# A change to a kernel

A Trainium2 kernel in Tile for eight cores. Each change is traced through the code before it is run; then its result is given, and at the end why.

## The inputs

From the reference program:

~~~python
D_MODEL = 1024
BATCH = 1
SEQ = 512
DEPTH = 1
GRID_W = 64
N_META = 16
NA_HEADS = 8
NA_HEAD_DIM = 64
NA_WIN_ROWS = 8
NA_WIN_COLS = 16
DIFF_HEADS = 4
DIFF_HEAD_DIM = 64
NA_WIDTH = NA_HEADS * NA_HEAD_DIM
DIFF_WIDTH = DIFF_HEADS * 2 * DIFF_HEAD_DIM
N_BRANCH = 2
IN_SPLITS = (NA_WIDTH, NA_WIDTH, NA_WIDTH, DIFF_WIDTH, DIFF_WIDTH, DIFF_WIDTH, D_MODEL, D_MODEL)
IN_COLS = sum(IN_SPLITS)
D_FF = -(-(8 * D_MODEL) // (3 * 256)) * 256
Q_BLOCK = 128
ROPE_THETA = 10000.0
NORM_EPS = 1e-6
SUBLN_EPS = 1e-5
kernel_name = "hybrid_natten_diffattn_gated_block"
_drawn_inputs = setup_float32
def setup_float32(seed: int = 0) -> dict:
    key = jax.random.key(0)
    ks = jax.random.split(key, 20)
    f32 = jnp.float32
    def nrm(k, shape, scale):
        return jax.random.normal(k, shape, f32) * scale
    return {
        "x": nrm(ks[0], (BATCH, SEQ, D_MODEL), 1.0),
        "meta_tokens": nrm(ks[1], (N_META, D_MODEL), 1.0),
        "mix_norm": 1.0 + nrm(ks[2], (DEPTH, D_MODEL), 0.02),
        "w_in": nrm(ks[3], (DEPTH, D_MODEL, IN_COLS), D_MODEL ** -0.5),
        "na_rpb": nrm(ks[4], (DEPTH, NA_HEADS, 2 * NA_WIN_ROWS - 1, 2 * NA_WIN_COLS - 1), 0.1),
        "lambda_q1": nrm(ks[5], (DEPTH, DIFF_HEAD_DIM), 0.1),
        "lambda_k1": nrm(ks[6], (DEPTH, DIFF_HEAD_DIM), 0.1),
        "lambda_q2": nrm(ks[7], (DEPTH, DIFF_HEAD_DIM), 0.1),
        "lambda_k2": nrm(ks[8], (DEPTH, DIFF_HEAD_DIM), 0.1),
        "diff_subln": 1.0 + nrm(ks[9], (DEPTH, 2 * DIFF_HEAD_DIM), 0.02),
        "w_na_out": nrm(ks[10], (DEPTH, NA_WIDTH, D_MODEL), NA_WIDTH ** -0.5),
        "w_diff_out": nrm(ks[11], (DEPTH, DIFF_WIDTH, D_MODEL), DIFF_WIDTH ** -0.5),
        "w_o": nrm(ks[12], (DEPTH, D_MODEL, D_MODEL), D_MODEL ** -0.5),
        "ffn_norm": 1.0 + nrm(ks[13], (DEPTH, D_MODEL), 0.02),
        "w_gate": nrm(ks[14], (DEPTH, D_MODEL, D_FF), D_MODEL ** -0.5),
        "w_up": nrm(ks[15], (DEPTH, D_MODEL, D_FF), D_MODEL ** -0.5),
        "w_down": nrm(ks[16], (DEPTH, D_FF, D_MODEL), D_FF ** -0.5),
        "final_norm": 1.0 + nrm(ks[17], (D_MODEL,), 0.02),
    }
def setup_float32(seed=0):
    import zlib
    import numpy as np
    out = dict(_drawn_inputs(seed))
    spreads = {}
    factors = {'mix_norm': 3.299,
     'na_rpb': 8.0,
     'lambda_q1': 8.0,
     'lambda_k2': 3.286,
     'diff_subln': 5.661,
     'ffn_norm': 3.968,
     'final_norm': 2.868}
    for name, (base, spread) in spreads.items():
        noise = np.random.default_rng([zlib.crc32(name.encode()), seed]).standard_normal(out[name].shape)
        drawn = base * np.exp(spread * noise) if base else spread * noise
        out[name] = __import__('jax').numpy.asarray(drawn.astype(out[name].dtype))
    for name, factor in factors.items():
        out[name] = (out[name] * factor).astype(out[name].dtype)
    return out
def setup_inputs():
    return {k: jnp.asarray(v).astype(jnp.bfloat16) for k, v in setup_float32(0).items()}
~~~

## The kernel

This version passes the check below.

~~~python
import numpy as np
import ml_dtypes
import concourse.bass as bass
from concourse import mybir
BF = mybir.dt.bfloat16
FH = mybir.dt.float16
F32 = mybir.dt.float32
OP = mybir.AluOpType
AF = mybir.ActivationFunctionType
AX = mybir.AxisListType
COMPUTE = {mybir.EngineType.PE, mybir.EngineType.Activation, mybir.EngineType.DVE, mybir.EngineType.Pool, mybir.EngineType.SP}
GROUPS = [list(range(8))]
ALL = ("core_a", "core_b", "hbm")
PARTS = [(0, 16), (16, 32), (48, 16)]
BAND = [0, 1, 3, 4]
ORDER = """
hv1:D pk0:P0 hv2:D hv0:D hv3:D pq0:P1 hv4:D hv5:G prm:P0 pk1:P hv6:D rbv:D hv7:D rlm:D pcol:P1 c16:D pmk:P2 rc:A pq1:P c16m:D uvk:D c16q:D pdk:P0
uvq:D pe0:P3 kD:D pdq:P0 pe1:P qD:A sd01:P1 kN:D sd00:P0 bias2:G vm:P2 md01:D qN:D ed01:A v2:P1 bias0:G md00:D cvm:A sd10:P1 cv2:A lamA:D v3:P0
ed00:A bias1:G md10:D lamE:A v1:P3 cv3:A lamB:D ed10:A vx:G rd00:D rd01:D sd11:P0 np0:D cv1:A v0:P2 rd10:D md11:D np1:A pgs:P1 nd0:D cv0:A pmn:P0
g0a:P3 gall:A ed11:A kNm:D td0:P1 sn2:P2 rd11:D cd0:A nd1:D sn3:P1 mn2:D td1:P0 mn3:D en2:A sn0:P0 cd1:A nn2:D sn1:P2 mn0:D en3:A g0b:P mn1:D en0:A
po:P1 nn3:D en1:A nn0:D tn3:P0 osq:A nn1:D tn2:P2 cn3:A g0c:P cn2:D od:A pss:P0 tn0:P2 rs:D tn1:P1 pow:G cn0:D g0d:P cn1:A g1a:P0 dg2:D gt0:D pon:P2
th0:A prb:P1 maN0:D g1b:P rg0:G maD:D maN1:A g1c:P ra:G g1d:P gt1:D pd0:P3 napG:G napD:D th1:A pd1:P1 m20:D pn0:P2 rg1:G pn1:P0 m10:D mm0:D m11:D
pxa:P1 m21:D mm1:D pxb:P
"""
WARM = "0"
KIND = [0, 1, 1, 2]
def input_shard_spec():
    return {
        "x": (None, ALL, None),
        "na_rpb": (None, ALL, None, None),
        "w_gate": (None, None, ALL),
        "w_up": (None, None, ALL),
        "w_down": (None, ALL, None),
    }
def _consts():
    half = 32
    inv = 10000.0 ** (-np.arange(half, dtype=np.float64) / half)
    grid = 16 + np.arange(512).reshape(8, 8, 8).transpose(1, 0, 2).reshape(512)
    pos = np.concatenate([grid, np.arange(16)])
    ang = pos[None, :] * inv[:, None]
    c = np.concatenate([np.cos(ang)] * 4, 0)
    s = np.concatenate([np.sin(ang), -np.sin(ang)] * 2, 0)
    kk = np.stack([c, s], 1)
    eye = np.eye(128)
    perm = np.zeros((128, 128))
    perm[np.arange(128), np.arange(128) ^ 32] = 1.0
    tabh = np.concatenate([eye, perm], 1).astype(np.float16)
    ropek = kk.reshape(128, 1056).astype(np.float16)
    p = 127 - np.arange(128)
    qq = 8 * (p // 64) + p % 8
    m = np.zeros((128, 2, 3, 32))
    for y, (j, b) in enumerate([(0, 0), (1, 8), (3, 32)]):
        qc = 16 * j + qq
        cs = np.clip(qc - 8, 0, 48)
        kc = b + np.arange(32)
        ok = (kc[None, :] >= cs[:, None]) & (kc[None, :] < cs[:, None] + 16)
        m[:, 0, y] = ok
        m[:, 1, y] = np.where(ok, 0.0, -1e30)
    tabb = np.concatenate([eye, eye[::-1], m.reshape(128, 192), np.kron(np.eye(32), np.ones((4, 4)))], 1).astype(ml_dtypes.bfloat16)
    return tabh, ropek, tabb
def kernel(tc, ins, outs):
    nc = tc.nc
    tabh_np, ropek_np, tabb_np = _consts()
    tabh_d = nc.inline_tensor(tabh_np, name="tabh")
    ropek_d = nc.inline_tensor(ropek_np, name="ropek")
    tabb_d = nc.inline_tensor(tabb_np, name="tabb")
    x = ins["x"][0]
    w_in = ins["w_in"][0].rearrange("(k p) c -> p k c", p=128)
    def kp(ap):
        return ap.rearrange("(k p) c -> p k c", p=128)
    with tc.sbuf_pool(name="main", bufs=1) as P, tc.tile_pool(name="scr", bufs=1, space=bass.MemoryType.DRAM) as D:
        hg = [P.tile([128, 4, 8, 64], FH, name=f"hg{h}") for h in range(2)]
        rb = P.tile([128, 8, 64], FH, name="rb")
        rg = [P.tile([128, 8, 64], FH, name=f"rg{i}") for i in range(2)]
        ra = P.tile([128, 8, 64], FH, name="ra")
        xh = [P.tile([128, 8, 8, T], FH, name=f"xh{p}") for p, (o, T) in enumerate(PARTS)]
        r2 = P.tile([128, 8, 64], FH, name="r2")
        yr = [P.tile([128, 8, 8, T], BF, name=f"yr{p}") for p, (o, T) in enumerate(PARTS)]
        oa = [P.tile([4 * T, 8, 256], BF, name=f"oa{p}") for p, (o, T) in enumerate(PARTS)]
        identt = P.tile([128, 128], BF, name="ident_s")
        tabb = P.tile([128, 448], BF, name="tabb_s")
        xl = P.tile([64, 1024], BF, name="xl")
        xm = P.tile([16, 1024], BF, name="xm")
        gv = P.tile([17, 128], BF, name="gv")
        z = P.tile([16, 64], BF, name="z")
        zd = D.tile([16, 64], BF, name="zd")
        tabh = P.tile([128, 256], FH, name="tabh_s")
        ropek = P.tile([128, 2, 528], FH, name="ropek_s")
        wn = P.tile([128, 8, 128], BF, name="wn")
        wk = P.tile([128, 8, 128], BF, name="wk")
        wq = P.tile([128, 8, 128], BF, name="wq")
        wv = P.tile([128, 8, 192], BF, name="wv")
        wga = P.tile([128, 8, 256], BF, name="wga")
        bz = P.tile([128, 8, 64], BF, name="bz")
        lamv = P.tile([128, 4, 64], BF, name="lamv")
        wna = P.tile([128, 4, 1024], BF, name="wna")
        wdf = P.tile([128, 4, 1024], BF, name="wdf")
        wo = P.tile([128, 8, 1024], BF, name="wo")
        wg = P.tile([128, 8, 352], BF, name="wg")
        wu = P.tile([128, 8, 352], BF, name="wu")
        wd = P.tile([128, 3, 1024], BF, name="wd")
        nc.gpsimd.memset(identt[:], 1.0)
        nc.gpsimd.affine_select(identt[:], identt[:], [[1, 128]], OP.is_equal, 0.0, base=0, channel_multiplier=-1)
        nc.scalar.dma_start(out=xl[:], in_=x)
        nc.scalar.dma_start(out=gv[0:8], in_=ins["mix_norm"][0].rearrange("(k p) -> k p", p=128))
        nc.scalar.dma_start(out=xm[:], in_=ins["meta_tokens"][:, :])
        dum = P.tile([128, 1], F32, name="dum")
        nc.vector.memset(dum[:], 0.0)
        nc.scalar.activation(dum[:], dum[:], AF.Exp)
        pid = nc.sync.partition_id()
        hd = (pid // 2) * 128
        nc.gpsimd.memset(z[:], 0.0)
        nc.gpsimd.dma_start(out=z[0:15, 16:47], in_=ins["na_rpb"][0, 0])
        nc.sync.dma_start(out=wk[:], in_=w_in[:, :, bass.ds(hd + 2048, 128)])
        nc.sync.dma_start(out=wq[:], in_=w_in[:, :, bass.ds(hd + 1536, 128)])
        nc.sync.dma_start(out=zd[:], in_=z[:])
        zap = zd[:]
        grow = P.tile([128, 256], BF, name="grow")
        def late_loads():
            nc.sync.dma_start(out=ropek[:].rearrange("p a t -> p (a t)"), in_=ropek_d[:, :])
            nc.sync.dma_start(out=tabh[:], in_=tabh_d[:, :])
            nc.sync.dma_start(out=wn[:, :, 0:64], in_=w_in[:, :, bass.ds(pid * 64, 64)])
            nc.sync.dma_start(out=wn[:, :, 64:128], in_=w_in[:, :, bass.ds(pid * 64 + 512, 64)])
            nc.sync.dma_start(out=wv[:, :, 64:192], in_=w_in[:, :, bass.ds(hd + 2560, 128)])
            nc.sync.dma_start(out=wv[:, :, 0:64], in_=w_in[:, :, bass.ds(pid * 64 + 1024, 64)])
            nc.sync.dma_start(out=tabb[:], in_=tabb_d[:, 128:576])
            for a in range(2):
                src = bass.AP(tensor=zap.tensor, offset=zap.offset + 8 * a, ap=[[64, 8], [1, 8], [1, 512]])
                nc.sync.dma_start(out=bz[64 * a:64 * a + 64].rearrange("p a b -> p (a b)"), in_=src)
            nc.sync.dma_start(out=wga[:], in_=w_in[:, :, bass.ds(pid * 256 + 3072, 256)])
            for i, n in enumerate(["lambda_q1", "lambda_q2", "lambda_k1", "lambda_k2"]):
                nc.sync.dma_start(out=lamv[:, i, :], in_=ins[n][0:1, :].to_broadcast([128, 64]))
            nc.sync.dma_start(out=gv[16:17], in_=ins["diff_subln"][0:1, :])
            nc.sync.dma_start(out=gv[8:16], in_=ins["ffn_norm"][0].rearrange("(k p) -> k p", p=128))
            nc.sync.dma_start(out=wdf[:], in_=kp(ins["w_diff_out"][0]))
            nc.sync.dma_start(out=wna[:], in_=kp(ins["w_na_out"][0]))
            nc.sync.dma_start(out=wo[:, 0:8:2], in_=kp(ins["w_o"][0])[:, 0:8:2])
            nc.sync.dma_start(out=wo[:, 1:8:2], in_=kp(ins["w_o"][0])[:, 1:8:2])
            nc.sync.dma_start(out=wg[:, 0:4], in_=kp(ins["w_gate"][0])[:, 0:4])
        def loads_after_attention():
            nc.sync.dma_start(out=wg[:, 4:8], in_=kp(ins["w_gate"][0])[:, 4:8])
        def loads_after_gate1():
            nc.sync.dma_start(out=wu[:], in_=kp(ins["w_up"][0]))
        def loads_after_merge():
            nc.sync.dma_start(out=wd[:, 0:2], in_=kp(ins["w_down"][0][0:256]))
            nc.sync.dma_start(out=wd[0:96, 2], in_=ins["w_down"][0][256:352])
            fn = ins["final_norm"][0:1024]
            nc.sync.dma_start(out=grow[:], in_=bass.AP(tensor=fn.tensor, offset=fn.offset, ap=[[0, 32], [256, 4], [1, 256]]))
        identb = identt[:]
        flip = tabb[:, 0:128]
        mask = tabb[:, 128:320].rearrange("p (a y c) -> p a y c", a=2, y=3)
        identh = tabh[:, 0:128]
        permh = tabh[:, 128:256]
        mhalf = P.tile([128, 2], F32, name="mhalf")
        nc.vector.memset(mhalf[:], -0.5)
        onesb = P.tile([128, 512], BF, name="onesb")
        nc.vector.memset(onesb[:], 1.0)
        onesh = P.tile([128, 128], FH, name="onesh")
        nc.vector.memset(onesh[:], 1.0)
        pn = [P.tile([128, 384], FH, name=f"pn{t}") for t in range(4)]
        pa = [P.tile([128, 640], FH, name=f"pa{t}") for t in range(2)]
        vxt = [P.tile([128, 64], FH, name=f"vxt{j}") for j in range(2)]
        vtm = P.tile([128, 192], FH, name="vtm")
        nc.gpsimd.memset(vtm[:], 0.0)
        for t in range(4):
            o = 64 * (BAND[t] % 2)
            if o:
                nc.gpsimd.memset(pn[t][:, 0:o], 0.0)
                nc.gpsimd.memset(vxt[t - 1][:], 0.0)
            nc.gpsimd.memset(pn[t][:, 272 + o:384], 0.0)
        for t in range(2):
            nc.gpsimd.memset(pa[t][:, 528:640], 0.0)
        va = P.tile([128, 4, 192], FH, name="va")
        mg = [P.tile([128, 8, 64], FH, name=f"mg{i}") for i in range(2)]
        ma = P.tile([128, 8, 64], FH, name="ma")
        hl = P.tile([128, 8, 64], FH, name="hl")
        hm = P.tile([128, 8, 16], FH, name="hm")
        qN = P.tile([64, 512], FH, name="qN")
        kN = P.tile([64, 528], FH, name="kN")
        qD = P.tile([128, 256], FH, name="qD")
        kD = P.tile([128, 528], FH, name="kD")
        xT = P.tile([128, 8, 64], BF, name="xT")
        x1 = [P.tile([128, 8, T], BF, name=f"x1{p}") for p, (o, T) in enumerate(PARTS)]
        xg = [P.tile([128, 8, T], FH, name=f"xg{p}") for p, (o, T) in enumerate(PARTS)]
        rall = P.tile([64, 2], F32, name="rall")
        nc.vector.memset(rall[:], 1.0)
        nlam = P.tile([128, 1], F32, name="nlam")
        gall = P.tile([128, 17], F32, name="gall")
        gmix = P.tile([128, 8], FH, name="gmix")
        fold = P.tile([128, 128], F32, name="fold")
        shared = [hg[0], hg[1], rb, ra, rg[0], rg[1], r2] + xh + yr + oa
        with tc.collective(replica_groups=GROUPS, sems=17, shared_outs=[t[:] for t in shared]) as cc:
            def flat(ap):
                n = len(ap.shape)
                return ap if n == 3 else ap.rearrange("p s a f -> p s (a f)")
            def gather(i, dst, src, pat="R p f -> S p R f"):
                inc = cc.remote_dma_broadcast_einops(dst, src, remote_sem=cc.sems[i], repeat=pat)
                cc.wait_inc(cc.sems[i], inc, acquire=[dst])
            def a2a(i, dst, src):
                inc = cc.remote_dma_broadcast_einops(flat(dst), flat(src), remote_sem=cc.sems[i], rearrange="R P S F -> S P R F")
                cc.wait_inc(cc.sems[i], inc, acquire=[dst])
            with tc.manual_schedule(engines=COMPUTE), tc.psum_pool(name="ps1", bufs=4) as PS, tc.sbuf_pool(name="w1", bufs=2) as W:
                warm = PS.tile([128, 512], F32, tag="sd1", name="warm", bufs=1)
                def dummy(n, w=512):
                    for i in range(n):
                        nc.tensor.matmul(warm[:, 0:w], onesb[:, 0:128], onesb[:, 0:w], start=True, stop=True)
                vpar = nc.vector.partition_id() % 2
                dummy(4)
                dummy(2, 128)
                pgm = PS.tile([128, 8], BF, tag="mm0", name="pgm", bufs=1)
                nc.tensor.transpose(pgm[:], gv[0:8, :], identb[0:8, 0:8])
                nc.vector.tensor_copy(gmix[:], pgm[:])
                tp = PS.tile([128, 8, 64], BF, tag="mm1", name="tp", bufs=1)
                for k in range(8):
                    nc.tensor.transpose(tp[:, k, :], xl[:, 128 * k:128 * k + 128], identb[0:64, 0:64])
                dummy(4)
                for h in range(2):
                    sl = slice(4 * h, 4 * h + 4)
                    nc.vector.tensor_tensor(hl[:, sl], tp[:, sl], gmix[:, sl].unsqueeze(2).to_broadcast([128, 4, 64]), OP.mult)
                    gather(h, hg[h][:], hl[:, sl], "R p k f -> S p k R f")
                junk = W.tile([64, 1024], BF, tag="junk", name="junk")
                nc.scalar.activation(junk[:], xl[:], AF.Square, accum_out=rall[:, 0:1])
                dgl = W.tile([64, 80], FH, tag="dg", name="dgl")
                rl = P.tile([128, 80], FH, name="rl")
                prl = PS.tile([128, 64], F32, tag="mm2", name="prl", bufs=1)
                rm = rl[:, 64:80]
                def row_rms(n, i, lo, hi, pr):
                    r = rall[0:n, i:i + 1]
                    nc.vector.tensor_scalar(r, r, 1.0 / 1024, 1e-6, OP.mult, OP.add)
                    nc.gpsimd.tensor_tensor(r, r, mhalf[0:n, 0:1], OP.pow)
                    nc.vector.tensor_scalar(dgl[0:n, lo:hi], identb[0:n, 0:n], r, None, OP.mult)
                    nc.tensor.matmul(pr[:], onesh[0:n, :], dgl[0:n, lo:hi], start=True, stop=True)
                    nc.vector.tensor_copy(rl[:, lo:hi], pr[:])
                row_rms(64, 0, 0, 64, prl)
                gather(2, rb[:], rl[:, 0:64])
                nc.vector.tensor_copy(ropek[0:1, 0, 0:1], rl[0:1, 0:1])
                late_loads()
                dummy(4)
                ppar = nc.tensor.partition_id() % 2
                tpm = PS.tile([128, 8, 16], BF, tag="mm3", name="tpm", bufs=1)
                for k in range(8):
                    nc.tensor.transpose(tpm[:, k, :], xm[:, 128 * k:128 * k + 128], identb[0:16, 0:16])
                nc.vector.tensor_tensor(hm[:], tpm[:], gmix[:].unsqueeze(2).to_broadcast([128, 8, 16]), OP.mult)
                junk2 = W.tile([16, 1024], BF, tag="junk", name="junk2")
                nc.scalar.activation(junk2[:], xm[:], AF.Square, accum_out=rall[0:16, 1:2])
                r = rall[0:16, 1:2]
                nc.vector.tensor_scalar(r, r, 1.0 / 1024, 1e-6, OP.mult, OP.add)
                nc.gpsimd.tensor_tensor(r, r, mhalf[0:16, 0:1], OP.pow)
                nc.vector.tensor_scalar(dgl[0:16, 64:80], identb[0:16, 0:16], r, None, OP.mult)
                nc.scalar.copy(xT[:], tp[:])
                hv = P.tile([128, 8, 512], FH, name="hv")
                rbv = P.tile([128, 512], FH, name="rbv")
                def blocks(ap):
                    return ap.rearrange("p r (b c) -> p b r c", c=8)
                def hs(k):
                    return blocks(hg[k // 4][:, k % 4])
                bt = P.tile([128, 3, 4, 8, 8], BF, name="bt")
                def bias(y, eng):
                    o = [16, 8, 0][y]
                    bv = bt[:, y].rearrange("p b r c -> p r b c")
                    mv = [mask[:, i, y].rearrange("p (b c) -> p b c", b=4).unsqueeze(1).to_broadcast([128, 8, 4, 8]) for i in range(2)]
                    eng.tensor_tensor(bv, bz[:, :, o:o + 32].rearrange("p r (b c) -> p r b c", b=4), mv[0], OP.mult)
                    eng.tensor_tensor(bv, bv, mv[1], OP.add)
                rbf = rbv[:]
                rbq = rbv[:].rearrange("p (g c) -> p g c", c=8)
                e0 = identb[:, 0:1]
                st = {}
                ops = {}
                rc = W.tile([128, 8], F32, tag="rc", name="rc")
                c16 = W.tile([128, 528], FH, tag="c16", name="c16")
                uvk = W.tile([128, 2, 528], FH, tag="uvk", name="uvk")
                c16q = W.tile([128, 256], FH, tag="c16q", name="c16q")
                uvq = W.tile([128, 2, 256], FH, tag="uvq", name="uvq")
                ptn = P.tile([128, 4, 3, 128], FH, name="ptn")
                ptd = P.tile([128, 5, 2, 128], FH, name="ptd")
                osq = W.tile([128, 256], BF, tag="osq", name="osq")
                od = W.tile([128, 256], F32, tag="od", name="od")
                rs = W.tile([128, 2], F32, tag="rs", name="rs")
                dg2 = W.tile([128, 2, 128], FH, tag="dg2", name="dg2")
                lprod = W.tile([128, 2, 64], F32, tag="lp", name="lprod")
                lsum = W.tile([128, 2], F32, tag="ls", name="lsum")
                def b4(ap, c=8):
                    return ap.rearrange("p (b r c) -> p b r c", b=8, c=c)
                def op(f):
                    ops[f.__name__] = f
                    return f
                def copy(e, out, in_, scale=None):
                    if scale is None:
                        (nc.scalar.copy if e == "A" else nc.vector.tensor_copy)(out, in_)
                    elif e == "A":
                        nc.scalar.activation(out, in_, AF.Copy, scale=scale)
                    else:
                        nc.vector.tensor_scalar(out, in_, scale, None, OP.mult)
                def psum(shape, dtype, name, tag="mm"):
                    st[name] = PS.tile(shape, dtype, tag=tag + st.get("slot", "0"), name=name, bufs=1)
                    return st[name]
                def small(name):
                    return W.tile([128, 1], F32, tag=name, name=name, bufs=8)
                for k in range(8):
                    ops[f"hv{k}"] = lambda e, k=k: (nc.gpsimd if e == "G" else nc.vector).tensor_copy(b4(hv[:, k]), hs(k))
                ops["prm"] = lambda e: nc.tensor.matmul(psum([128, 16], F32, "prm", "sd")[:], onesh[0:16, :], dgl[0:16, 64:80], start=True, stop=True)
                ops["rlm"] = lambda e: copy(e, rm, st["prm"][:])
                ops["rbv"] = lambda e: (nc.gpsimd if e == "G" else nc.vector).tensor_copy(b4(rbv[:]), blocks(rb[:]))
                @op
                def lamA(e):
                    nc.vector.tensor_tensor(lprod[:], lamv[:, 0:2, :], lamv[:, 2:4, :], OP.mult)
                    nc.vector.reduce_sum(lsum[:], lprod[:], axis=AX.X)
                ops["lamE"] = lambda e: nc.scalar.activation(lsum[:], lsum[:], AF.Exp)
                @op
                def lamB(e):
                    nc.vector.tensor_tensor(nlam[:], lsum[:, 1:2], lsum[:, 0:1], OP.subtract)
                    nc.vector.tensor_scalar(nlam[:], nlam[:], -0.2, None, OP.add)
                def proj(out, w, lo, hi):
                    for k in range(lo, hi):
                        nc.tensor.matmul(out, w[:, k, :], hs(k), start=k == 0, stop=k == 7)
                def meta(out, w):
                    for k in range(8):
                        nc.tensor.matmul(out, w[:, k, :], hm[:, k, :], start=k == 0, stop=k == 7)
                ops["pe0"] = lambda e: proj(psum([128, 512], F32, "pe")[:], wn, 0, 4)
                ops["pe1"] = lambda e: proj(st["pe"][:], wn, 4, 8)
                ops["pmn"] = lambda e: meta(psum([128, 16], F32, "pmn")[:], wn)
                ops["pk0"] = lambda e: proj(psum([128, 512], F32, "pk")[:], wk, 0, 4)
                ops["pk1"] = lambda e: proj(st["pk"][:], wk, 4, 8)
                ops["pmk"] = lambda e: meta(psum([128, 16], F32, "pmk")[:], wk)
                @op
                def pcol(e):
                    t = psum([128, 8], F32, "pcol", "sd")
                    for i in range(0, 8, 2):
                        nc.tensor.matmul(t[:, i:i + 1], rbv[:, 64 * i:64 * i + 128], e0, start=True, stop=True)
                    nc.tensor.matmul(t[0:16, 7:8], rm, e0, start=True, stop=True)
                @op
                def rc_(e):
                    copy(e, rc[:, 0:7:2], st["pcol"][:, 0:7:2])
                    copy(e, rc[0:16, 7:8], st["pcol"][0:16, 7:8])
                ops["rc"] = rc_
                ops["qN"] = lambda e: nc.vector.scalar_tensor_tensor(qN[:], st["pe"][0:64], 0.125, rbf[0:64], OP.mult, OP.mult)
                ops["kN"] = lambda e: nc.vector.tensor_tensor(kN[:, 0:512], st["pe"][64:128], rbf[64:128], OP.mult)
                ops["kNm"] = lambda e: nc.vector.tensor_tensor(kN[:, 512:528], st["pmn"][64:128], rm[64:128], OP.mult)
                for y in range(3):
                    ops[f"bias{y}"] = lambda e, y=y: bias(y, nc.vector if e == "D" else nc.gpsimd)
                ops["c16"] = lambda e: nc.vector.tensor_tensor(c16[:, 0:512], st["pk"][:], rbf, OP.mult)
                ops["c16m"] = lambda e: nc.vector.tensor_tensor(c16[:, 512:528], st["pmk"][:], rm, OP.mult)
                ops["uvk"] = lambda e: nc.vector.tensor_tensor(uvk[:], ropek[:], c16[:].unsqueeze(1).to_broadcast([128, 2, 528]), OP.mult)
                @op
                def pdk(e):
                    t = psum([128, 1024], F32, "pdk", "sd")
                    for i, m in enumerate((identh, permh)):
                        nc.tensor.matmul(t[:, 0:512], m, uvk[:, i, 0:512], start=i == 0, stop=i == 1)
                    for i, m in enumerate((identh, permh)):
                        nc.tensor.matmul(t[:, 512:528], m, uvk[:, i, 512:528], start=i == 0, stop=i == 1)
                ops["kD"] = lambda e: copy(e, kD[:], st["pdk"][:, 0:528])
                def pq(t, lo, hi):
                    for k in range(lo, hi):
                        nc.tensor.matmul(t[:], wq[:, k, :], hs(k)[:, :, :, bass.ds(ppar * 4, 4)], start=k == 0, stop=k == 7)
                ops["pq0"] = lambda e: pq(psum([128, 256], F32, "pq"), 0, 4)
                ops["pq1"] = lambda e: pq(st["pq"], 4, 8)
                ops["c16q"] = lambda e: nc.vector.scalar_tensor_tensor(c16q[:].rearrange("p (g c) -> p g c", c=4), st["pq"][:].rearrange("p (g c) -> p g c", c=4), 0.125, rbq[:, :, bass.ds(vpar * 4, 4)], OP.mult, OP.mult)
                ops["uvq"] = lambda e: nc.vector.tensor_tensor(uvq[:].rearrange("p a (g c) -> p a g c", c=4), ropek[:, :, 0:512].rearrange("p a (g c) -> p a g c", c=8)[:, :, :, bass.ds(vpar * 4, 4)], c16q[:].rearrange("p (g c) -> p g c", c=4).unsqueeze(1).to_broadcast([128, 2, 64, 4]), OP.mult)
                @op
                def pdq(e):
                    t = psum([128, 256], F32, "pdq")
                    for i, m in enumerate((identh, permh)):
                        nc.tensor.matmul(t[:], m, uvq[:, i, :], start=i == 0, stop=i == 1)
                ops["qD"] = lambda e: copy(e, qD[:], st["pdq"][:])
                def sn(j):
                    s = psum([128, 272], F32, f"sn{j}")
                    lhs = qN[:, 128 * j:128 * j + 128]
                    nc.tensor.matmul(s[:, 0:256], lhs, kN[:, 64 * BAND[j]:64 * BAND[j] + 256], start=True, stop=False)
                    nc.tensor.matmul(s[:, 0:256], flip, bt[:, KIND[j]].rearrange("p b r c -> p (b r c)"), start=False, stop=True)
                    nc.tensor.matmul(s[:, 256:272], lhs, kN[:, 512:528], start=True, stop=True)
                def rowmax(n, w):
                    nm = st["m" + n] = small("nm")
                    nc.vector.tensor_reduce(nm[:], st["s" + n][:, 0:w], AX.X, OP.max, negate=True)
                def pnv(j):
                    o = 64 * (BAND[j] % 2)
                    return pn[j][:, o:o + 272]
                def expo(n, w, p):
                    sm = st["z" + n] = small("sm")
                    nc.scalar.activation(p, st["s" + n][:, 0:w], AF.Exp, bias=st["m" + n][:], accum_out=sm[:])
                def nn(j):
                    sm = st[f"zn{j}"]
                    nc.vector.reciprocal(sm[:], sm[:])
                    nc.vector.tensor_scalar(pnv(j), pnv(j), sm[:], None, OP.mult)
                def tn(j):
                    t = psum([128, 3, 128], FH, f"tn{j}")
                    for kb in range(3):
                        nc.tensor.transpose(t[:, kb, :], pn[j][:, 128 * kb:128 * kb + 128], identh)
                for j in range(4):
                    ops[f"sn{j}"] = lambda e, j=j: sn(j)
                    ops[f"mn{j}"] = lambda e, j=j: rowmax(f"n{j}", 272)
                    ops[f"en{j}"] = lambda e, j=j: expo(f"n{j}", 272, pnv(j))
                    ops[f"nn{j}"] = lambda e, j=j: nn(j)
                    ops[f"tn{j}"] = lambda e, j=j: tn(j)
                    ops[f"cn{j}"] = lambda e, j=j: copy(e, ptn[:, j], st[f"tn{j}"][:])
                def sd(t, c):
                    lo = 64 * c
                    s = psum([128, 1024], F32, f"sd{t}{c}", "sd")
                    qs = qD[lo:lo + 64, 128 * t:128 * t + 128]
                    nc.tensor.matmul(s[:, 0:512], qs, kD[lo:lo + 64, 0:512], start=True, stop=True)
                    nc.tensor.matmul(s[:, 512:528], qs, kD[lo:lo + 64, 512:528], start=True, stop=True)
                def ed(t, c):
                    p = st["p", t, c] = W.tile([128, 528], FH, tag=f"pc{c}", name="pc")
                    expo(f"d{t}{c}", 528, p[:])
                def rd(t, c):
                    s = st[f"zd{t}{c}"]
                    nc.vector.reciprocal(s[:], s[:])
                    if c:
                        nc.vector.tensor_tensor(s[:], s[:], nlam[:], OP.mult)
                def np_(t, e):
                    p0 = st["p", t, 0]
                    copy(e, p0[:], p0[:], st[f"zd{t}0"][:])
                def nd(t):
                    nc.vector.scalar_tensor_tensor(pa[t][:, 0:528], st["p", t, 1][:], st[f"zd{t}1"][:], st["p", t, 0][:], OP.mult, OP.add)
                def td(t):
                    tpp = psum([128, 5, 128], FH, f"td{t}", "sd")
                    for kb in range(5):
                        nc.tensor.transpose(tpp[:, kb, :], pa[t][:, 128 * kb:128 * kb + 128], identh)
                for t in range(2):
                    for c in range(2):
                        ops[f"sd{t}{c}"] = lambda e, t=t, c=c: sd(t, c)
                        ops[f"md{t}{c}"] = lambda e, t=t, c=c: rowmax(f"d{t}{c}", 528)
                        ops[f"ed{t}{c}"] = lambda e, t=t, c=c: ed(t, c)
                        ops[f"rd{t}{c}"] = lambda e, t=t, c=c: rd(t, c)
                    ops[f"np{t}"] = lambda e, t=t: np_(t, nc.vector if e == "D" else nc.gpsimd)
                    ops[f"nd{t}"] = lambda e, t=t: nd(t)
                    ops[f"td{t}"] = lambda e, t=t: td(t)
                    ops[f"cd{t}"] = lambda e, t=t: copy(e, ptd[:, :, t, :], st[f"td{t}"][:])
                def ht(k, i):
                    return hv[:, k, 64 * i:64 * i + 128]
                def v(i):
                    t = psum([128, 192], F32, f"v{i}")
                    for k in range(8):
                        nc.tensor.matmul(t[:], ht(k, 2 * i), wv[:, k, :], start=k == 0, stop=k == 7)
                for i in range(4):
                    ops[f"v{i}"] = lambda e, i=i: v(i)
                    ops[f"cv{i}"] = lambda e, i=i: copy(e, va[:, i, :], st[f"v{i}"][:], rc[:, 2 * i:2 * i + 1])
                @op
                def vm(e):
                    t = psum([16, 192], F32, "vm")
                    for k in range(8):
                        nc.tensor.matmul(t[:], hm[:, k, :], wv[:, k, :], start=k == 0, stop=k == 7)
                ops["cvm"] = lambda e: copy(e, vtm[0:16, :], st["vm"][:], rc[0:16, 7:8])
                @op
                def vx(e):
                    for j in range(2):
                        nc.gpsimd.tensor_copy(vxt[j][0:64, :], va[0:64, 2 + j, 0:64])
                        nc.gpsimd.tensor_copy(vxt[j][64:80, :], vtm[0:16, 0:64])
                ops["pgs"] = lambda e: nc.tensor.transpose(psum([128, 17], BF, "pgs")[:], gv[:], identb[0:17, 0:17])
                ops["gall"] = lambda e: copy(e, gall[:], st["pgs"][:])
                @op
                def po(e):
                    t = psum([128, 256], F32, "po")
                    for kb in range(5):
                        nc.tensor.matmul(t[:], va[:, kb, 64:192] if kb < 4 else vtm[:, 64:192], ptd[:, kb].rearrange("p t q -> p (t q)"), start=kb == 0, stop=kb == 4)
                ops["osq"] = lambda e: nc.scalar.activation(osq[:], st["po"][:], AF.Square)
                ops["od"] = lambda e: copy(e, od[:], st["po"][:], gall[:, 16:17])
                @op
                def pss(e):
                    t = psum([128, 2], F32, "pss")
                    for i in range(2):
                        nc.tensor.matmul(t[:, i:i + 1], osq[:, 128 * i:128 * i + 128], onesb[:, 0:1], start=True, stop=True)
                ops["rs"] = lambda e: nc.vector.tensor_scalar(rs[:], st["pss"][:], 1.0 / 128, 1e-5, OP.mult, OP.add)
                ops["pow"] = lambda e: nc.gpsimd.tensor_tensor(rs[:], rs[:], mhalf[:], OP.pow)
                ops["dg2"] = lambda e: [nc.vector.tensor_scalar(dg2[:, i, :], identh, rs[:, i:i + 1], 0.8, OP.mult, OP.mult) for i in range(2)]
                ops["prb"] = lambda e: nc.tensor.matmul(psum([128, 256], F32, "prb")[:], onesh[:], dg2[:].rearrange("p a b -> p (a b)"), start=True, stop=True)
                ops["maD"] = lambda e: nc.vector.tensor_tensor(ma[:, :, 0:32].rearrange("p s (b c) -> p b s c", c=4), od[:].rearrange("p (b s c) -> p b s c", b=8, c=4),
                                                               st["prb"][:].rearrange("p (b s c) -> p b s c", b=8, c=4), OP.mult)
                @op
                def pon(e):
                    t = psum([64, 8, 64], F32, "pon")
                    for j in range(4):
                        for kb in range(3):
                            odd = BAND[j] % 2
                            lhs = va[:, BAND[j] // 2 + kb, 0:64] if kb < 2 else vxt[j - 1][:] if odd else vtm[:, 0:64]
                            nc.tensor.matmul(t[:, 2 * j:2 * j + 2].rearrange("p s c -> p (s c)"), lhs, ptn[:, j, kb, :], start=kb == 0, stop=kb == 2)
                for u in range(2):
                    ops[f"maN{u}"] = lambda e, u=u: copy(e, ma[64 * u:64 * u + 64, :, 32:64].rearrange("p s (b c) -> p b s c", c=4),
                                                         st["pon"][:].rearrange("p b (s c) -> p b s c", c=8)[:, :, :, 4 * u:4 * u + 4])
                def ra_(e):
                    a2a(3, ra[:], ma[:])
                    nc.gpsimd.tensor_copy(fold[:], tabb[:, 320:448])
                    nc.gpsimd.tensor_copy(wg[0:1, 4, 0:1], ma[0:1, 7, 63:64])
                    loads_after_attention()
                ops["ra"] = ra_
                for i in range(2):
                    for n in range(4):
                        ops[f"g{i}{'abcd'[n]}"] = lambda e, i=i, n=n: proj((psum([128, 512], F32, f"g{i}") if n == 0 else st[f"g{i}"])[:], wga[:, :, 128 * i:128 * i + 128], 2 * n, 2 * n + 2)
                def gt(i):
                    t = st["gt", i] = W.tile([128, 512], F32, tag="gt", name="gt")
                    nc.vector.tensor_tensor(t[:], st[f"g{i}"][:], rbf, OP.mult)
                def th(i):
                    for u in range(2):
                        nc.scalar.activation(mg[i][:, :, 32 * u:32 * u + 32].rearrange("p s (b c) -> p b s c", c=4),
                                             st["gt", i][:].rearrange("p (b s c) -> p b s c", b=8, c=8)[:, :, :, 4 * u:4 * u + 4], AF.Tanh, scale=0.5)
                def rg_(i):
                    a2a(4 + i, rg[i][:], mg[i][:])
                    if i == 1:
                        nc.gpsimd.tensor_copy(wu[0:1, 0, 0:1], mg[1][0:1, 7, 63:64])
                        loads_after_gate1()
                for i in range(2):
                    ops[f"gt{i}"] = lambda e, i=i: gt(i)
                    ops[f"th{i}"] = lambda e, i=i: th(i)
                    ops[f"rg{i}"] = lambda e, i=i: rg_(i)
                nap = P.tile([128, 4, 64], FH, name="nap")
                m2, m1, mm = [[W.tile([128, 4, 64], d, tag=f"{n}{g}", name=f"{n}{g}") for g in range(2)] for n, d in (("mb", F32), ("mc", F32), ("mm", BF))]
                def nap_(u, eng):
                    for e in range(2):
                        eng(nap[64 * e:64 * e + 64, :, 32 * u:32 * u + 32], ra[64 * u:64 * u + 64, e::2, 32:64])
                ops["napD"] = lambda e: nap_(0, nc.vector.tensor_copy)
                ops["napG"] = lambda e: nap_(1, nc.gpsimd.tensor_copy)
                def pdf(g):
                    t = psum([128, 4, 64], F32, f"pd{g}")
                    for d in range(4):
                        for k in range(4):
                            c = 256 * d + 128 * g
                            nc.tensor.matmul(t[:, d, :], wdf[:, k, c:c + 128], ra[:, 2 * k:2 * k + 2, 0:32], start=k == 0, stop=k == 3)
                def pna(g):
                    t = psum([128, 4, 64], F32, f"pn{g}")
                    for d in range(4):
                        for k in range(4):
                            c = 256 * d + 128 * g
                            nc.tensor.matmul(t[:, d, :], wna[:, k, c:c + 128], nap[:, k, :], start=k == 0, stop=k == 3)
                for g in range(2):
                    ops[f"pd{g}"] = lambda e, g=g: pdf(g)
                    ops[f"pn{g}"] = lambda e, g=g: pna(g)
                    ops[f"m2{g}"] = lambda e, g=g: nc.vector.scalar_tensor_tensor(m2[g][:], rg[g][:, 4:8], 1.0, st[f"pd{g}"][:], OP.add, OP.mult)
                    ops[f"m1{g}"] = lambda e, g=g: nc.vector.scalar_tensor_tensor(m1[g][:], rg[g][:, 0:4], 1.0, st[f"pn{g}"][:], OP.add, OP.mult)
                    ops[f"mm{g}"] = lambda e, g=g: nc.vector.tensor_tensor(mm[g][:], m1[g][:], m2[g][:], OP.add)
                def px(kg):
                    t = psum([128, 8, 64], F32, "px", "sd") if kg == 0 else st["px"]
                    for d in range(8):
                        for k in range(4):
                            nc.tensor.matmul(t[:, d, :], wo[:, 2 * k + kg, 128 * d:128 * d + 128], mm[kg][:, k, :].rearrange("p (h b c) -> p b h c", h=2, c=4),
                                             start=kg == 0 and k == 0 and d == 0, stop=kg == 1 and k == 3 and d == 7, skip_group_check=True)
                ops["pxa"] = lambda e: px(0)
                ops["pxb"] = lambda e: px(1)
                for step in ORDER.split():
                    name, e = step.split(":")
                    st["slot"] = e[1:]
                    ops[name](e[0])
                px = st["px"]
                warm = PS.tile([128, 512], F32, tag="sd" + WARM, name="warm2", bufs=1)
                dummy(6)
                xsq = W.tile([128, 8, 64], BF, tag="xsq", name="xsq")
                def x_new(p):
                    o, T = PARTS[p]
                    nc.vector.scalar_tensor_tensor(x1[p][:], px[:, :, o:o + T], 0.5, xT[:, :, o:o + T], OP.mult, OP.add)
                    nc.scalar.activation(xsq[:, :, o:o + T], x1[p][:], AF.Square)
                def x_gain(p):
                    nc.vector.tensor_tensor(xg[p][:], x1[p][:], gall[:, 8:16].unsqueeze(2).to_broadcast([128, 8, PARTS[p][1]]), OP.mult)
                x_new(0)
                x_gain(0)
                gather(6, xh[0][:], xg[0][:], "R p k f -> S p R k f")
                x_new(1)
                x_new(2)
                x_gain(1)
                gather(7, xh[1][:], xg[1][:], "R p k f -> S p R k f")
                pr = PS.tile([64, 1], F32, tag="mm0", name="pr", bufs=1)
                for k in range(8):
                    nc.tensor.matmul(pr[:], xsq[:, k, :], onesb[:, 0:1], start=k == 0, stop=k == 7)
                rx = W.tile([64, 1], F32, tag="rx", name="rx")
                nc.vector.tensor_scalar(rx[:], pr[:], 1.0 / 1024, 1e-6, OP.mult, OP.add)
                nc.gpsimd.tensor_tensor(rx[:], rx[:], mhalf[0:64, 0:1], OP.pow)
                x_gain(2)
                dg3 = P.tile([64, 64], FH, name="dg3")
                nc.vector.tensor_scalar(dg3[:], identh[0:64, 0:64], rx[:], None, OP.mult)
            with tc.psum_pool(name="ps3", bufs=3, reuse_waits="tile") as PS, tc.sbuf_pool(name="w3", bufs=2) as W:
                act, un, red = {}, {}, {}
                def mm(p, f):
                    o, T = PARTS[p]
                    m = 128 if f < 2 else 96
                    if f == 0:
                        act[p] = W.tile([128, 3, 8 * T], BF, tag=f"act{p}", name="act", bufs=1)
                    pgu = PS.tile([128, 2, 8, T], F32, tag="pg", name="pgu")
                    for i, w in enumerate((wg, wu)):
                        for k in range(8):
                            nc.tensor.matmul(pgu[:m, i], w[:, k, 128 * f:128 * f + m], xh[p][:, :, k, :], start=k == 0, stop=k == 7)
                    un[p, f] = pgu
                def e1(p, f, mul=nc.gpsimd):
                    o, T = PARTS[p]
                    m = 128 if f < 2 else 96
                    rv = r2[:, :, o:o + T]
                    gs = W.tile([128, 8, T], F32, tag="gs", name="gs")
                    nc.vector.tensor_tensor(gs[:m], un[p, f][:m, 0], rv[:m], OP.mult)
                    th = W.tile([128, 8, T], F32, tag="th", name="th")
                    nc.scalar.activation(th[:m], gs[:m], AF.Tanh, scale=0.5)
                    us = W.tile([128, 8, T], F32, tag="us", name="us")
                    nc.vector.scalar_tensor_tensor(us[:m], un[p, f][:m, 1], 0.5, rv[:m], OP.mult, OP.mult)
                    gu = W.tile([128, 8, T], F32, tag="gu", name="gu")
                    mul.tensor_tensor(gu[:m], gs[:m], us[:m], OP.mult)
                    un[p, f, 1] = th, gu
                def e2(p, f):
                    m = 128 if f < 2 else 96
                    th, gu = un[p, f, 1]
                    nc.vector.scalar_tensor_tensor(act[p][:m, f, :].rearrange("p (s t) -> p s t", s=8), th[:m], 1.0, gu[:m], OP.add, OP.mult)
                def down(p, hooks={}):
                    o, T = PARTS[p]
                    ym = W.tile([128, 8, 8, T], BF, tag=f"ym{p}", name="ym", bufs=1)
                    pys = {}
                    steps = [(d, f) for f in range(3) for d in range(4)]
                    for d, f in steps:
                        hooks.get((d, f), lambda: None)()
                        if f == 0:
                            pys[d] = PS.tile([128, 2, 8 * T], F32, tag="py" if d < 3 else "pg", name="py")
                        py = pys[d]
                        m = 128 if f < 2 else 96
                        for e in range(2):
                            nc.tensor.matmul(py[:, e], wd[:m, f, 256 * d + 128 * e:256 * d + 128 * e + 128], act[p][:m, f, :],
                                             start=f == 0 and e == 0, stop=f == 2 and e == 1, skip_group_check=True)
                        if f == 2:
                            (nc.vector.tensor_copy if d % 2 == 0 else nc.scalar.copy)(ym[:, :, 2 * d:2 * d + 2, :].rearrange("p s e f -> p e s f"), py[:].rearrange("p e (s f) -> p e s f", s=8))
                    a2a(10 + p, yr[p][:], ym[:])
                def red_s(p):
                    src = yr[p]
                    for n in (4, 2, 1):
                        dst = W.tile([128, n, 8, PARTS[p][1]], F32, tag=f"rs{n}", name="rsum", bufs=1)
                        red[p, n] = lambda a=src, d=dst, n=n: nc.gpsimd.tensor_tensor(d[:], a[:, 0:n], a[:, n:2 * n], OP.add)
                        src = dst
                    red[p] = src
                def red_y(p):
                    o, T = PARTS[p]
                    yb = W.tile([128, 2, T, 4], BF, tag="yb", name="yb")
                    nc.gpsimd.tensor_tensor(yb[:].rearrange("p e t q -> p q e t"), red[p][:, 0].rearrange("p (q e) t -> p q e t", e=2), x1[p][:].rearrange("p (q e) t -> p q e t", e=2), OP.add)
                    red[p] = yb
                def red_a(p, hooks={}):
                    o, T = PARTS[p]
                    pz = PS.tile([128, 8, T], F32, tag="pg", name="pz")
                    for s in range(8):
                        hooks.get(s, lambda: None)()
                        nc.tensor.matmul(pz[:], identb, yr[p][:, s], start=s == 0, stop=s == 7)
                    yb = W.tile([128, 2, T, 4], BF, tag="yb", name="yb")
                    nc.vector.tensor_tensor(yb[:].rearrange("p e t q -> p q e t"), pz[:].rearrange("p (q e) t -> p q e t", e=2), x1[p][:].rearrange("p (q e) t -> p q e t", e=2), OP.add)
                    red[p] = yb
                def red_b(p):
                    o, T = PARTS[p]
                    n, yb = 4 * T, red[p]
                    pf = PS.tile([n, 256], F32, tag="py", name="pf") if p else PS.tile([n, 256], F32, tag="pf", name="pf", bufs=1)
                    for e in range(2):
                        nc.tensor.matmul(pf[:, 128 * e:128 * e + 128], yb[:, e].rearrange("p t q -> p (t q)"), identb, start=True, stop=True)
                    junk = W.tile([n, 256], BF, tag="junk", name="junk3")
                    ss = W.tile([n, 1], F32, tag="ss", name="ss")
                    nc.scalar.activation(junk[:], pf[:, 0:256], AF.Square, accum_out=ss[:])
                    if p == 0:
                        pg = W.tile([n, 256], F32, tag="pg", name="pg4")
                        nc.vector.tensor_tensor(pg[:], pf[:], grow[0:n], OP.mult)
                        pf = pg
                    red[p] = pf, ss
                def red_c(p):
                    o, T = PARTS[p]
                    n = 4 * T
                    pf, ss = red[p]
                    pfs = PS.tile([n, 1], F32, tag="pfs", name="pfs", bufs=1)
                    nc.tensor.matmul(pfs[:], fold[0:n, 0:n], ss[:], start=True, stop=True)
                    ro = W.tile([n, 1], F32, tag="ro", name="ro")
                    nc.vector.tensor_scalar(ro[:], pfs[:], 1.0 / 1024, 1e-6, OP.mult, OP.add)
                    nc.gpsimd.tensor_tensor(ro[:], ro[:], mhalf[0:n, 0:1], OP.pow)
                    red[p] = pf, ro
                def red_d(p):
                    o, T = PARTS[p]
                    n = 4 * T
                    pf, ro = red[p]
                    of = W.tile([n, 256], BF, tag="of", name="of")
                    if p == 0:
                        nc.gpsimd.tensor_tensor(of[:], pf[:], ro[:].to_broadcast([n, 256]), OP.mult)
                    else:
                        nc.vector.scalar_tensor_tensor(of[:], pf[:], ro[:], grow[0:n], OP.mult, OP.mult)
                    if p == 1:
                        gather(14, oa[p][0:64], of[0:64])
                        gather(16, oa[p][64:128], of[64:128])
                    else:
                        gather(13 + p, oa[p][:], of[:])
                def fill(n):
                    t = PS.tile([128, 512], F32, tag="py", name="warm3")
                    for i in range(n):
                        nc.tensor.matmul(t[:], onesb[:, 0:128], onesb[:], start=True, stop=True)
                def store(p, eng=nc.sync, halves=(0, 2)):
                    o, T = PARTS[p]
                    n = 2 * T
                    ov = outs[0][0].rearrange("(r h) (q d) -> (h q) r d", r=8, q=4)
                    lo, hi = n * halves[0], n * halves[1]
                    eng.dma_start(out=ov[4 * o + lo:4 * o + hi], in_=oa[p][lo:hi])
                with tc.manual_schedule(engines=COMPUTE):
                    mm(0, 0)
                    prx = PS.tile([128, 64], F32, tag="pfs", name="prx", bufs=1)
                    nc.tensor.matmul(prx[:], onesh[0:64, :], dg3[:], start=True, stop=True)
                    rxb = P.tile([128, 64], FH, name="rxb")
                    nc.scalar.copy(rxb[:], prx[:])
                    gather(9, r2[:], rxb[:])
                    gather(8, xh[2][:], xg[2][:], "R p k f -> S p R k f")
                    nc.gpsimd.tensor_copy(wd[0:1, 0, 0:1], rxb[0:1, 0:1])
                    loads_after_merge()
                    mm(0, 1)
                    e1(0, 0)
                    mm(0, 2)
                    e1(0, 1)
                    e2(0, 0)
                    mm(1, 0)
                    e1(0, 2)
                    e2(0, 1)
                    e2(0, 2)
                    down(0)
                    e1(1, 0)
                    mm(1, 1)
                    e2(1, 0)
                    e1(1, 1)
                    mm(1, 2)
                    e2(1, 1)
                    e1(1, 2)
                    mm(2, 0)
                    e2(1, 2)
                    red_s(0)
                    red[0, 4]()
                    e1(2, 0)
                    down(1)
                    e2(2, 0)
                    red[0, 2]()
                    red[0, 1]()
                    red_y(0)
                    mm(2, 1)
                    e1(2, 1, nc.vector)
                    mm(2, 2)
                    e2(2, 1)
                    e1(2, 2, nc.vector)
                    e2(2, 2)
                    down(2, {(2, 1): lambda: red_b(0), })
                    red_c(0)
                    red_a(1)
                    red_d(0)
                    red_b(1)
                    red_a(2)
                    red_c(1)
                    red_b(2)
                    store(0)
                    red_d(1)
                    red_c(2)
                    store(1, nc.sync, (0, 1))
                    red_d(2)
                    store(1, nc.sync, (1, 2))
                    store(2)
~~~

## The check

Each version is built for the chip and then run in the instruction-level simulator with its race detector on. The run must end, and the outputs must be finite and agree with the reference within bounds. A version can fail by a data race, a semaphore race, a deadlock, NaN or inf, wrong values, a read of memory that it has not written, or a refusal by the build. The simulator fills memory that was never written with NaN and refuses most reads of bytes that still belong to an earlier tile. Tile gives a tile its slot at its first write; tiles of one tag take their slots in the order in which the code first writes them, while other ready work may be reordered; a deadlock over slots is found when the kernel is built.

## Change 1, to the kernel above

~~~diff
--- before.py
+++ after.py
@@ -610,6 +610,7 @@
                         if f == 2:
                             (nc.vector.tensor_copy if d % 2 == 0 else nc.scalar.copy)(ym[:, :, 2 * d:2 * d + 2, :].rearrange("p s e f -> p e s f"), py[:].rearrange("p e (s f) -> p e s f", s=8))
                     a2a(10 + p, yr[p][:], ym[:])
+                    return ym
                 def red_s(p):
                     src = yr[p]
                     for n in (4, 2, 1):
@@ -640,10 +641,6 @@
                     junk = W.tile([n, 256], BF, tag="junk", name="junk3")
                     ss = W.tile([n, 1], F32, tag="ss", name="ss")
                     nc.scalar.activation(junk[:], pf[:, 0:256], AF.Square, accum_out=ss[:])
-                    if p == 0:
-                        pg = W.tile([n, 256], F32, tag="pg", name="pg4")
-                        nc.vector.tensor_tensor(pg[:], pf[:], grow[0:n], OP.mult)
-                        pf = pg
                     red[p] = pf, ss
                 def red_c(p):
                     o, T = PARTS[p]
@@ -655,6 +652,12 @@
                     nc.vector.tensor_scalar(ro[:], pfs[:], 1.0 / 1024, 1e-6, OP.mult, OP.add)
                     nc.gpsimd.tensor_tensor(ro[:], ro[:], mhalf[0:n, 0:1], OP.pow)
                     red[p] = pf, ro
+                def red_g(p):
+                    n = 4 * PARTS[p][1]
+                    pf, ro = red[p]
+                    pg = W.tile([n, 256], F32, tag="pg", name="pg4")
+                    nc.vector.tensor_tensor(pg[:], pf[:], grow[0:n], OP.mult)
+                    red[p] = pg, ro
                 def red_d(p):
                     o, T = PARTS[p]
                     n = 4 * T
@@ -711,20 +714,23 @@
                     red_s(0)
                     red[0, 4]()
                     e1(2, 0)
-                    down(1)
-                    e2(2, 0)
                     red[0, 2]()
                     red[0, 1]()
                     red_y(0)
+                    down(1)
+                    e2(2, 0)
                     mm(2, 1)
                     e1(2, 1, nc.vector)
+                    red_b(0)
                     mm(2, 2)
                     e2(2, 1)
                     e1(2, 2, nc.vector)
+                    red_c(0)
                     e2(2, 2)
-                    down(2, {(2, 1): lambda: red_b(0), })
-                    red_c(0)
+                    red_g(0)
+                    ym = down(2)
                     red_a(1)
+                    nc.gpsimd.tensor_copy(oa[0][0:1, 0, 0:1], ym[0:1, 7, 7, 0:1])
                     red_d(0)
                     red_b(1)
                     red_a(2)
~~~

### Trace

1. The hunks in order.
 - `return ym` in `down`: exposes SBUF tile `ym2`, tag `ym2`, bufs 1, shape [128,8,8,16] BF for p=2.
 - `red_b` loses its p=0 block: the SBUF `pg` product with `grow`.
 - New `red_g(p)`: the same product, reading PSUM `pf` and writing SBUF tag `pg`.
 - Schedule: `red[0, 2]`, `red[0, 1]` and `red_y(0)` move ahead of `down(1)`; `red_b(0)` moves before `mm(2, 2)`; `red_c(0)` before `e2(2, 2)`; `red_g(0)` before `down(2)`. The hook at (2,1) goes.
 - New gpsimd copy from `ym` into `oa[0][0:1, 0, 0:1]`, before `red_d(0)`.

2. Returning `ym`. `down(2)` sends it by `a2a(12, yr[2][:], ym[:])`, which only reads it. The tag has bufs 1 and one user per p, so the slot is never recycled. The source `ym[0:1,7,7,0:1]` lies in d=3: `2*d:2*d+2` gives 6:8, written at step (3,2) by `nc.scalar.copy`, since d is odd. The later read therefore has a writer and waits for ACT. It runs beside the DMA as another read, so the two do not conflict.

3. Does any path now give gpsimd a PSUM operand? `red_d(0)` runs `nc.gpsimd.tensor_tensor(of[:], pf[:], ...)`, and the Trainium skill's PSUM page says GpSimd cannot touch PSUM. After `red_b(0)`, `red[0]` is (PSUM pf, ss); after `red_c(0)`, (PSUM pf, ro); after `red_g(0)`, (SBUF pg, ro). `red_g(0)` precedes `red_d(0)`, so the operand is SBUF. For p=1 and 2, `red_d` uses `nc.vector`, with one PSUM tensor input. `red_g` itself is on VectorE with PSUM pf and SBUF `grow`, so only one of its tensors is in PSUM.

4. `pf` of p=0 and its lifetime. Its tag is `pf`, bufs 1, and it is the only user. PE writes it in `red_b(0)`, ACT reads it for Square, then DVE reads it in `red_g(0)`. Could ACT and DVE collide on the bank? Tile orders same-bank accesses of two engines within a tensor, so DVE waits for ACT. The banks total pg 3 + py 3 + pf 1 + pfs 1 = 8, as before.

5. Slots by tag.
 - `pg` in PSUM: `mm(2,0)`, `down(1)` d=3, `mm(2,1)`, `mm(2,2)`, `down(2)` d=3, `pz` 1, `pz` 2. The moved steps add no `pg` PSUM tile, so this order is unchanged.
 - `py`: d=0..2 of `down(1)`, then `down(2)`, then `pf` of p=1 and p=2. Unchanged.
 - `pfs`: `prx`, then p=0, 1, 2. `prx` is read by `nc.scalar.copy(rxb[:], prx[:])` long before. The p=0 tile is read by DVE's `ro` scale; p=1 waits on that.
 - `yb`, bufs 2: p=0 by gpsimd, p=1 and p=2 by DVE. The third write needs `red_b(0)`'s matmuls done, and those are early on PE.

6. Can the reordered queues lock? Pool: `red[0,4]` waits for `yr[0]`, then `e1(2,0)`'s multiply, then `red[0,2]`, `red[0,1]`, `red_y(0)`. `e1(2,0)` needs `mm(2,0)`, already earlier on PE. `yr[0]` needs every core's `down(0)`, which depends on none of this. PE: `down(1)`, `mm(2,1)`, `red_b(0)` waiting for `yb`, then `mm(2,2)`. Pool's chain up to `yb` needs nothing PE issues after `red_b(0)`. ACT: tanh of (2,1), Square of pf, tanh of (2,2). PE's `red_c(0)` waits for that Square, which waits for `red_b(0)` earlier on PE. DVE: `us` of (2,2), `ro`, `e2(2,2)`, `red_g(0)`; `ro` waits for `pfs`, which precedes `down(2)` on PE. Each wait points backwards, so no cycle appears.

7. Does moving `red_y(0)` read anything unset? `red_s(0)` sets `red[0]` to the n=1 sum; `red[0, 2]()` and `red[0, 1]()` fill it before `red_y(0)` on the same engine. `x1[0]` is old. `grow` is loaded in `loads_after_merge`, and Tile's dependency holds `red_g(0)` until it lands.

8. Now the copy `nc.gpsimd.tensor_copy(oa[0][0:1, 0, 0:1], ym[0:1, 7, 7, 0:1])`. Its types match (BF to BF) and its target is SBUF, so the operands are legal. But `oa[0]` is in `shared`, given as `shared_outs=[t[:] for t in shared]`, and it is the destination of `gather(13, ...)`, with pattern "R p f -> S p R f". Index [0,0,0] is partition 0 of rank 0's block, so on every core S that word is also written by core 0's broadcast. Nothing before this change wrote a shared destination locally inside the collective.

9. Question: is core 3's local write ordered before core 0's remote write into core 3? On core 0, the send follows core 0's own copy: Pool order and the destination dependency give that much. On core 3, the copy waits for core 3's own `down(2)`. Core 0's send needs core 0's `of`, from core 0's `pg`, `ro` and `down(2)`. The latest data core 0 has taken from core 3 on that path is `yr[0]`, acquired through semaphore 10, sent after core 3's `down(0)`, plus earlier gathers. `red_a(1)` on core 0 waits for `yr[1]`, sent after core 3's `down(1)`, again before its `down(2)`. `yr[2]` is not needed before core 0's send. So no data chain runs from core 3's copy to core 0's send.

10. Might a readiness handshake close it? `gather` prints one send with `remote_sem=cc.sems[i]` and one `cc.wait_inc(..., acquire=[dst])`. Each of the 17 semaphores serves one transfer, and no printed line has the receiver release `oa[0]` after the new copy. The shared buffers are handed over where `tc.collective(...)` opens, long before the copy. Whether the helper emits a fresh ready signal per send, waiting for local accesses of `dst`, is in code not printed. If it did, core 0 would wait for core 3's copy and the order would hold; the verdict cannot rest on that. `acquire` only orders core 3's accesses traced after the wait.

11. The consequence if unordered. If core 0 runs ahead of core 3, the late copy replaces `out` data by a `ym` element, and `store(0)` writes it. With cores in near lock-step, the copy comes first by time and the values come out right, but two writes to one word still have nothing ordering them, and the check has a race detector. The race is thus met ahead of wrong values.

12. Weighing. The schedule moves, slots and the split of `red_g` hold. The copy into `oa[0]` is a local write to a buffer that peers may already be writing. A data race between that copy and core 0's broadcast for semaphore 13 is the expected first failure; the remaining doubt is an unseen per-transfer readiness signal, which would make it pass.

Verdict before the run: it fails with a data race (chance of passing: 32 in 100).

### Result

The version failed with a data race.

~~~text
concourse.bass_interp.WorkerRaceCondition: Worker process crashed during simulation: 2 (exit code 1), 3 (exit code 1), 4 (exit code 1), 5 (exit code 1), 6 (exit code 1), 7 (exit code 1), 8 (exit code 1)
Worker 2 raised bass_rust.RaceCondition: Multi-core race on oa0_112: prior op issued by core 1, current op issued by core 0 (detected on core 1)
WRITE(oa0_112) without proper synchronization with prior op WRITE(oa0_112) which is core 1 Pool instruction #54, but this WRITE is only synchronized with core 1 Pool instructions through #44.
Prior Instruction I-1235 :  PL TensorCopy out=[dt.bfloat16@oa0_112_set:[[2048, 1], [1, 1]]] in=[dt.bfloat16@ym_1189_set+1008:[[1024, 1], [1, 1]]]  update:S[Pool_88]++1 layer=timed_kernel
Current Instruction I-1238 :  PL RemoteDMABroadcastHostgenTriggerAnt wait:S[Pool_88]>=49 out=[dt.bfloat16@oa0_112_set:[[2048, 64], [1, 2048]]] in=[dt.bfloat16@of_1236_set:[[256, 64], [1, 256]]] contiguous_bytes=512 remote_sem=114 remote_sem_name=collective_13_88 local_sem_update=SyncUpdate(sync_type='semaphore', id=138, ant_name='DMAHOSTGEN2_88', update_mode='sem-add-imm', update_value=16, update_reg=None) src_stride_d=0 src_stride_i=262144 src_stride_j=0 dst_stride_s=512 dst_stride_i=262144 dst_stride_j=0 dim_i=64 dim_j=1 dst_shared=False cce=0 cce_dtype=0 replica_group_size=8 port_peer_only= [cut]
Prior Instruction Traceback:
File "kernel.py", line 733, in kernel
nc.gpsimd.tensor_copy(oa[0][0:1, 0, 0:1], ym[0:1, 7, 7, 0:1])
Current Instruction Traceback:
File "kernel.py", line 734, in kernel
red_d(0)
File "kernel.py", line 674, in red_d
gather(13 + p, oa[p][:], of[:])
File "kernel.py", line 197, in gather
inc = cc.remote_dma_broadcast_eino
~~~

## Trying a fix

Steps 8 and 9 found it: on core 1, Pool instruction #54 (I-1235, line 733) writes `oa0_112`, while core 0's broadcast I-1238 (line 734, `collective_13_88`) is synchronized only through #44. The hold on the send needs a private target; `z` has no later reader.

~~~diff
--- before.py
+++ after.py
@@ -731,5 +731,5 @@
                     ym = down(2)
                     red_a(1)
-                    nc.gpsimd.tensor_copy(oa[0][0:1, 0, 0:1], ym[0:1, 7, 7, 0:1])
+                    nc.gpsimd.tensor_copy(z[0:1, 0:1], ym[0:1, 7, 7, 0:1])
                     red_d(0)
                     red_b(1)
~~~

No core now writes `oa[0]` locally, so the broadcast on semaphore 13 meets no local write. The copy still waits for `ym` and precedes the product and send of `red_d(0)` in Pool's manual order. Writing `z` waits only for its early DMA to `zd`, and no space is added. The remaining risk is a fault in the moved reduction steps that the race hid; steps 3 to 7 speak against one. Chance of passing: 90 in 100.

The patched version passed the check.

The run confirms that the race is gone and that the moved reduction steps pass together; it does not test each hunk alone. The patched version was not run on a chip. The patch cures the fault: Pool still waits for `ym` before `red_d(0)`, as the change intended, and no overlap and no part of the change is given up beyond the target of the copy.

## Why change 1 failed

The deciding rule, from the message, is that a local write to a push destination and the remote sender's write to the same bytes must be ordered, one before the other. Here the copy is traced before the wait for semaphore 13, so only an order of the copy before the push could have held, and nothing gives it. The sender's wait on its own Pool semaphore says nothing of the receiver's copy. Before the change no local instruction wrote `oa[0]` inside the collective, and the pushes of the eight ranks fill separate slots.

On a chip the printed code permits harm (not run). If core 0's word lands before core 1's copy, the copy replaces it with a `ym` element. Core 1's own push follows that copy on Pool, and the full count of semaphore 13 includes that push, so `store(0)` reads later and writes the wrong word out.

The trace in hindsight. Steps 8 and 9 decided it, and the message shows the same pair, with core 1 where the trace took core 3.

Recounted: seven times 128 plus seven times 16 gives the printed offset 1008 of `ym`; the PSUM tags take 3+3+1+1 = 8 banks; transfers 0 to 16 use 17 semaphores, one each.

Step 10 left open what helper code not printed might do; the failed run settles that no readiness signal orders core 1's copy before core 0's send. The trace named no second fault, and the patched version passed with the moved steps in place.

To carry over. When a change adds a local write to a buffer that peers push into, even one word used only to delay an engine, check that every remote sender that writes those bytes is ordered after that write on the receiving core, or that the write comes after the receiver's wait for the full count and the pushed value is no longer needed. Program order on each core, and the local dependency of its own send, do not give that order.
